# A change to a kernel

A Trainium2 kernel in raw Bass. Each change is traced through the code before it is run; then its result is given, and at the end why.

## The inputs

From the reference program:

~~~python
D_MODEL = 2048
BATCH = 1
SEQ = 256
DEPTH = 2
BLOCK_Q = 128
RMS_EPS = 1e-6
ROPE_THETA = 10000.0
MASK_VALUE = -1e30
DA_HEADS = 8
DA_QK_DIM = 128
DA_V_DIM = 2 * DA_QK_DIM
DA_WIDTH = DA_HEADS * DA_V_DIM
LAMBDA_STD = 0.1
SB_HEADS = 16
SB_HEAD_DIM = 128
SB_WIDTH = SB_HEADS * SB_HEAD_DIM
SEGMENT_SIZES = (
    2 * DA_HEADS * DA_QK_DIM,
    2 * DA_HEADS * DA_QK_DIM,
    DA_WIDTH,
    DA_WIDTH,
    SB_WIDTH,
    SB_WIDTH,
    SB_WIDTH,
    SB_WIDTH,
    D_MODEL,
    D_MODEL,
)
IN_COLS = sum(SEGMENT_SIZES)
N_META = 16
D_MIX = D_MODEL
CONV_W = D_MIX // 4
CONV_K = 31
HEAD_DIM = 64
N_HEADS = (D_MIX // 2) // HEAD_DIM
N_KV = 4
GROUP = N_HEADS // N_KV
ATT_W = N_HEADS * HEAD_DIM
KV_W = N_KV * HEAD_DIM
WINDOW = 128
BLOCK = 128
ROT_DIM = HEAD_DIM // 4
ROPE_THETA_2 = 500000.0
LRU_W = D_MIX // 4
LRU_HEADS = 8
LRU_HEAD_DIM = LRU_W // LRU_HEADS
LRU_CONV_K = 4
LRU_C = 8.0
IN_TOTAL = sum(IN_WIDTHS)
OUT_IN = CONV_W + ATT_W + LRU_W
LN_EPS = 1e-5
def setup_inputs(seed=0):
    out = dict(first_inputs(seed))
    for name, value in second_inputs(seed + 1).items():
        if name != "x":
            out[name + "_2"] = value
    return out
def setup_inputs(seed=0):
    import zlib
    import numpy as np
    out = dict(_drawn_inputs(seed))
    spreads = {}
    factors = {'norm_gain': 3.489,
     'qk_q_gain': 8.0,
     'qk_k_gain': 8.0,
     'lambda_k2': 7.725,
     'subln_gain': 8.0,
     'ln_in_g_2': 2.858,
     'conv_dw_b_2': 8.0,
     'conv_ln_g_2': 52.799,
     'conv_ln_b_2': 51.985,
     'conv_pw_b_2': 38.121,
     'attn_sinks_2': 45.672,
     'lru_conv_b_2': 8.0,
     'lru_ba_2': 200.0,
     'lru_bx_2': 64.0,
     'ln_in_b_2': 4.047}
    for name, (base, spread) in spreads.items():
        noise = np.random.default_rng([zlib.crc32(name.encode()), seed]).standard_normal(out[name].shape)
        drawn = base * np.exp(spread * noise) if base else spread * noise
        out[name] = __import__('jax').numpy.asarray(drawn.astype(out[name].dtype))
    for name, factor in factors.items():
        out[name] = (out[name] * factor).astype(out[name].dtype)
    return out
~~~

## The kernel

This version passes the check below. Parts that the changes do not touch are left out, as marked.

~~~python
from contextlib import ExitStack
import itertools
import math
import numpy as np
import concourse.bass as bass
from concourse import mybir
F32 = mybir.dt.float32
F32R = mybir.dt.float32r
ACT = mybir.ActivationFunctionType
ALU = mybir.AluOpType
AX = mybir.AxisListType
P = 128
DEPTH = 2
D = 2048
SEQ = 256
KC = D // P
# ... lines 17 to 30 left out
R_LAM = R_QK + 4 * P
R_SUBLN = R_LAM + 4 * P
R_COLS = R_SUBLN + 2 * P
# ... lines 34 to 52 left out
RAW_STEPS = [("shift", 4), ("shift", 5)] + [(step, m) for m in range(4) for step in ("shift", "scale")] + [("scale", 4), ("scale", 5)]
# ... lines 54 to 118 left out
def build_program(nc, weights, x_in, consts1, params1, kept1, rope1, meta_in, ln_in, consts2, params2,
                  mats2, rows2, out):
    with ExitStack() as ctx:
# ... lines 122 to 143 left out
        kept = mem.place("kept", [P, DEPTH, KC + 2])
# ... lines 145 to 164 left out
        par = mem.place("par", [P, R_COLS], at=qn_at)
# ... lines 166 to 174 left out
        subln = mem.place("subln", [P, 256])
# ... lines 176 to 178 left out
        set_loaded, cst_loaded, par_loaded = sem("set_loaded"), sem("cst_loaded"), sem("par_loaded")
        first_hi, first_lo = sem("first_hi"), sem("first_lo")
        const_set, scale_due = sem("const_set"), sem("scale_due")
        tables_ready, lam_dots, lam_exps, lam_ready = sem("tables_ready"), sem("lam_dots"), sem("lam_exps"), sem("lam_ready")
        x_ss, x_rstd = sem("x_ss"), sem("x_rstd")
# ... lines 184 to 291 left out
        def raw_done(step, m):
            return 2 + RAW_STEPS.index((step, m)) + 1
        def of_tokens(l, i):
            return FROM[l] if QUERY <= i < QUERY + 8 or i >= RGATE else 0
        def score_parts(l):
            return ((S1, S0), (S0, S_COLS)) + (() if FROM[l] else ((SMETA, S1),))
        def masking(l, c):
            parts = len(score_parts(l))
            each = [1, parts, 1, 1, 1, 1]
            count = sum(8 * (len(score_parts(m)) + 5) for m in range(l)) + sum(each) * c
            return list(itertools.accumulate(each, initial=count))[1:]
        def exps_made(l, c):
            return sum(8 * (2 * len(score_parts(m)) + 1) for m in range(l)) + (2 * len(score_parts(l)) + 1) * (c + 1)
        def scaled(l, c):
            return sum(16 * len(score_parts(m)) for m in range(l)) + 2 * len(score_parts(l)) * (c + 1)
        block = ctx.enter_context(nc.Block())
        n_halves = weights.shape[0]
        def kind_of(l, i, kind):
            return {"kind": kind, "l": l, "i": i, "k": 8 * l + i, "n": HEADS * l + i + (0 if kind == "DA" else 8)}
        def layer_steps(eng, l, first, step):
            first(kind_of(l, 0, "DA"))
            with eng.Fori(1, 8) as i:
                step(kind_of(l, i, "DA"), kind_of(l, i - 1, "DA"))
            step(kind_of(l, 0, "SB"), kind_of(l, 7, "DA"))
            with eng.Fori(1, 8) as i:
                step(kind_of(l, i, "SB"), kind_of(l, i - 1, "SB"))
            step(None, kind_of(l, 7, "SB"))
        def first_unit(this, prev):
            m = this or prev
            step_units = 2 * m["i"] + (0 if m["kind"] == "DA" else 16)
            return UNITS1 * m["l"] + step_units + (0 if this else 2)
        @block.sync
        def _(sp):
            def x_part(f):
                c = slice(256 * f, 256 * f + 256)
                sp.dma_start(X[:, :, c], x_in[:, c].rearrange("(t p) n -> p t n", p=P)).then_inc(x_loaded[f], 16)
            x_part(0)
            sp.dma_start(cst[:, C_ID:C_ID + P], consts1[:, C_ID:C_ID + P]).then_inc(set_loaded, 16)
            sp.dma_start(kept[:, :, :], kept1).then_inc(set_loaded, 16)
            for slot in range(RING):
                sp.dma_start(raw[:, slot, :], weights[slot]).then_inc(raw_loaded[slot], 16)
                x_part(slot + 1)
            for f in range(RING + 1, 8):
                x_part(f)
            with sp.Fori(1, n_halves // RING) as r:
                for slot in range(RING):
                    sp.wait_ge(split_ready, RING * r + (slot + 1 - RING))
                    sp.dma_start(raw[:, slot, :], weights[bass.ds(RING * r + slot, 1), :, :].rearrange("a p n -> p (a n)"))\
                      .then_inc(raw_loaded[slot], 16)
            for n, (t, j) in enumerate(OUT_ORDER):
                sp.wait_ge(out_copied2, n + 1)
                sp.dma_start(out[t * P:t * P + P, columns_of(j)], out_rows[:, t, columns_of(j)]).then_inc(out_stored, 16)
            sp.wait_ge(out_stored, 8 * 16)
        @block.gpsimd
        def _(pool):
            pool.memset(half_neg, -0.5).then_inc(const_set, 1)
            for f in range(8):
                pool.wait_ge(x_loaded[f], 16)
            pool.dma_start(cst[:, P:C_COLS], consts1[:, P:C_COLS]).then_inc(cst_loaded, 16)
            def scale(*operands):
                pool.sem_inc(scale_due, 1)
                return pool.tensor_scalar(*operands)
            def rsqrt_mean(out_, sums, tmp, count, var_sem, value, rs_sem):
                scale(tmp, sums, 1.0 / count, RMS_EPS, ALU.mult, ALU.add).then_inc(var_sem, 1)
                pool.wait_ge(var_sem, value)
                pool.tensor_tensor(out_, tmp, half_neg[:, 0:tmp.shape[1]], ALU.pow).then_inc(rs_sem, 1)
            def layer_start(l):
                pool.wait_ge(y_ready, 4 * l)
                pool.dma_start(par[:, :], params1[l]).then_inc(par_loaded, 16)
                pool.dma_start(ropeC[:, :, :, :], rope1[0]).then_inc(par_loaded, 16)
                pool.dma_start(ropeS[:, :, :, :], rope1[1]).then_inc(par_loaded, 16)
                pool.wait_ge(const_set, 2)
                def row_factors(value):
                    pool.wait_ge(x_ss, 2 * (l + 1))
                    rsqrt_mean(rstdx, ssx, x_tmp, D, tables_ready, value, x_rstd)
                    pool.wait_ge(x_rstd, 2 * l + 1)
                    scale(half_rstdx, rstdx, 0.5, None, ALU.mult).then_inc(x_rstd, 1)
                if l == 0:
                    row_factors(1)
                pool.wait_ge(par_loaded, 48 * (l + 1))
                pool.wait_ge(set_loaded, 32)
                for t in range(NT):
# ... lines 374 to 382 stand in the diff
            def rotate(m):
                pool.wait_ge(qk_evac, m["n"] + 1)
                pool.tensor_tensor(SQ[:, :, :, :], QK[:, :, :, :], QK[:, :, :, :], ALU.mult).then_inc(qk_sq, 1)
                pool.wait_ge(qk_sum, m["k"] + 1)
                rsqrt_mean(qk_rstd, qk_ss, qk_tmp, P, rotating, 8 * m["k"] + 1, qk_rs)
                q4 = [QK[:, t, :, :].rearrange("p (a m) d -> p a m d", a=2) for t in range(NT)]
                s4 = [SQ[:, t, :, :].rearrange("p (a m) d -> p a m d", a=2) for t in range(NT)]
                n4 = [QN[:, t, :, :].rearrange("p (a m) d -> p a m d", a=2) for t in range(NT)]
                for t in range(NT):
                    c = ropeC[:, t, :, :].unsqueeze(2).to_broadcast([P, 2, 2, P])
                    s = ropeS[:, t, :, :].unsqueeze(2).to_broadcast([P, 2, 2, P])
                    H = P // 2
                    pool.tensor_tensor(n4[t], q4[t], c, ALU.mult).then_inc(rotating, 1)
                    pool.tensor_tensor(s4[t][:, :, :, 0:H], q4[t][:, :, :, H:P], s[:, :, :, 0:H], ALU.mult).then_inc(rotating, 1)
                    pool.tensor_tensor(s4[t][:, :, :, H:P], q4[t][:, :, :, 0:H], s[:, :, :, H:P], ALU.mult).then_inc(rotating, 1)
                pool.wait_ge(rotating, 8 * m["k"] + 7)
                pool.tensor_tensor(QN[:, :, :, :], QN[:, :, :, :], SQ[:, :, :, :], ALU.add).then_inc(rotating, 1)
                pool.wait_ge(rotating, 8 * m["k"] + 8)
                pool.wait_ge(qk_rs, m["k"] + 1)
                r = qk_rstd.rearrange("p (t a) -> p t a", t=NT).unsqueeze(3).to_broadcast([P, NT, 4, P])
                pool.tensor_tensor(QN[:, :, :, :], QN[:, :, :, :], r, ALU.mult).then_inc(qn_ready, 1)
            def silu_z(m):
                z = VZ[:, :, 1, :]
                pool.wait_ge(z_tanh, m["n"] + 1)
                scale(ZG[:, :, :], TZ[:, :, :], 0.5, 0.5, ALU.mult, ALU.add).then_inc(z_half, 1)
                pool.wait_ge(z_half, m["n"] + 1)
                if m["kind"] == "DA":
                    pool.tensor_tensor(ZG[:, :, :], ZG[:, :, :], z, ALU.mult).then_inc(head_steps, 1)
                    pool.wait_ge(head_steps, 2 * m["k"] + 1)
                    g = subln[:, :].unsqueeze(1).to_broadcast([P, NT, 256])
                    pool.tensor_tensor(ZG[:, :, :], ZG[:, :, :], g, ALU.mult).then_inc(z_ready, 1)
                else:
                    pool.tensor_tensor(ZG[:, :, :], ZG[:, :, :], z, ALU.mult).then_inc(z_ready, 1)
            def head_norm(m):
                pool.wait_ge(o_sq, 2 * (m["k"] + 1))
                rsqrt_mean(o_rstd, o_ss, o_tmp, 256, head_steps, 2 * m["k"] + 2, o_rs)
            def step(this, prev):
                if prev:
                    silu_z(prev)
                    if prev["kind"] == "DA":
                        head_norm(prev)
                if this and this["kind"] == "DA":
                    rotate(this)
            for l in range(DEPTH):
                layer_start(l)
                layer_steps(pool, l, rotate, step)
                with pool.Fori(0, 4) as j:
                    for b in range(2):
                        pool.wait_ge(gate_tanh, 8 * l + 2 * j + b + 1)
                        scale(gate[b][:, :, :], gate[b][:, :, :], 0.5, 0.5, ALU.mult, ALU.add)\
                            .then_inc(gate_ready, 1)
            pool.wait_ge(y_ready, 4 * DEPTH)
            pool.wait_ge(yT_lo, 8 * DEPTH)
            pool.dma_start(cst2[:, :], consts2).then_inc(in2_loaded, 16)
            pool.dma_start(meta_rows[:, :], meta_in).then_inc(in2_loaded, 16)
            pool.dma_start(gin[:, :], ln_in).then_inc(in2_loaded, 16)
            for l in range(DEPTH):
                pool.dma_start(par2[l][:, :], params2[l]).then_inc(par2_loaded, 16)
            pool.dma_start(mat2[:, :], mats2[0]).then_inc(par2_loaded, 16)
            pool.memset(small2[:, :], 0.0).then_inc(set2, 1)
            pool.memset(ones_d[:, :], 1.0 / D).then_inc(set2, 1)
            pool.wait_ge(set2, 2)
            pool.memset(half2, -0.5).then_inc(set2, 1)
            pool.memset(small2[:, 2:3], 1.0).then_inc(set2, 1)
            pool.memset(V2[:, 2, :], 0.0).then_inc(set2, 1)
            pool.wait_ge(set2, 5)
            def prepare(l):
                pool.wait_ge(par2_loaded, 48 + 16 * l)
                done = [0]
                def chain(ins):
                    done[0] += 1
                    ins.then_inc(prep, 1)
                    pool.wait_ge(prep, PREP * l + done[0])
                lam = par2[l][:, R2_LAM:R2_LAM + 4]
                e, z, zz, poly, big = sp_t[1:6]
                chain(scale(hb, par2[l][:, R2_BA:R2_BA + 8], 0.5, None, ALU.mult))
                chain(scale(neg_sink, par2[l][:, R2_SINK:R2_SINK + 16], -1.0, None, ALU.mult))
                chain(scale(hb_ln, par2[l][:, R2_LNB:R2_LNB + 4], 0.5, None, ALU.mult))
                chain(scale(sp_t[0], lam, -1.0, None, ALU.mult))
                chain(scale(big, sp_t[0], 0.0, None, ALU.max))
                chain(scale(z, lam, 0.0, None, ALU.max))
                chain(pool.tensor_tensor(sp_t[0], big, z, ALU.add))
                pool.wait_ge(prep_exp, l + 1)
                chain(scale(z, e, 2.0, None, ALU.add))
                chain(scale(zz, half2.to_broadcast([P, 4]), 2.0, None, ALU.mult))
                chain(pool.tensor_tensor(z, z, zz, ALU.pow))
                chain(pool.tensor_tensor(z, e, z, ALU.mult))
                chain(pool.tensor_tensor(zz, z, z, ALU.mult))
                chain(scale(poly, zz, 1.0 / 17, None, ALU.mult))
                for n in (15, 13, 11, 9, 7, 5, 3):
                    chain(scale(poly, poly, 1.0 / n, None, ALU.add))
                    chain(pool.tensor_tensor(poly, poly, zz, ALU.mult))
                chain(scale(poly, poly, 1.0, 2.0, ALU.add, ALU.mult))
                chain(pool.tensor_tensor(poly, poly, z, ALU.mult))
                chain(pool.tensor_tensor(poly, poly, big, ALU.add))
                chain(scale(spl, poly, LRU_C, None, ALU.mult))
                chain(scale(neg_spl, spl, -1.0, None, ALU.mult))
                assert done[0] == PREP
            def cos_part(l, c):
                pool.wait_ge(tile_copied, 40 * l + MADE[QUERY + c])
                pool.wait_ge(q_ready, 3 * (8 * l + c))
                k = FROM[l]
                pool.tensor_tensor(Qc[:, k:TOK], PJ[:, QUERY + c, k:TOK], cst2[:, E_COS + k:E_COS + TOK], ALU.mult).then_inc(q_cos, 1)
            prepare(0)
            for l in range(DEPTH):
                for c in range(8):
                    cos_part(l, c)
                if l + 1 < DEPTH:
                    pool.wait_ge(pw_ready, 4 * (l + 1))
                    pool.dma_start(mat2[:, :], mats2[l + 1]).then_inc(par2_loaded, 16)
                    prepare(l + 1)
            pool.wait_ge(tile_ready, 56 * LAST + 40)
            pool.dma_start(GB_rows[:, :, :].rearrange("p a n -> p (a n)"), rows2).then_inc(in2_loaded, 16)
        @block.scalar
        def _(act):
            def split(u, a, b):
                for s in range(a, b):
                    unit, slot, again = u + s // HALVES, s % RING, s % HALVES // RING
                    act.wait_ge(raw_loaded[slot], 16 * (2 * unit + again + 1))
                    if slot < RING - 1:
                        act.wait_ge(split_free[slot], 2 * unit + again)
                    elif again:
                        act.wait_ge(split_free[slot], unit + 1)
                    else:
                        act.wait_ge(acc_ready, unit)
                    act.activation(w_hi[:, slot, :], raw[:, slot, :], ACT.Copy).then_inc(hi_ready, 1)
            def split2(n):
                use, slot = HALVES * U2 + n, n % RING
                act.wait_ge(raw_loaded[slot], 16 * (use // RING + 1))
                if n >= RING:
                    of, count = RELEASED[n - RING]
                    act.wait_ge(tile_ready if of is None else split_free[of], count)
                elif slot < RING - 1:
                    act.wait_ge(split_free[slot], 2 * U2)
                else:
                    act.wait_ge(acc_ready, U2)
                act.activation(w_hi[:, slot, :], raw[:, slot, :], ACT.Copy).then_inc(hi_ready, 1)
            def h_hi(l, f):
                act.wait_ge(hT_turned, 8 * l + f + 1)
                for c in (2 * f, 2 * f + 1):
                    ins = act.activation(hT[0][:, c, :], work[:, f % 4, c % 2 * SEQ:(c % 2 + 1) * SEQ], ACT.Copy,
                                         scale=kept[:, l, c:c + 1])
                ins.then_inc(hT_hi, 1)
            def square_x(t):
                act.activation(rows[:, t, :], X[:, t, :], ACT.Square, accum_out=ssx[:, t:t + 1]).then_inc(x_ss, 1)
            def layer_start(l):
                u = UNITS1 * l
                if l == 0:
                    act.wait_ge(const_set, 2)
                    act.activation(small[:, 90:91], U[:, 0, 0:1], ACT.Copy)
                    act.wait_ge(set_loaded, 32)
                    act.wait_ge(raw_loaded[0], 16)
                    act.activation(w_hi[:, 0, 0:512], raw[:, 0, 0:512], ACT.Copy).then_inc(first_hi, 1)
                    h_hi(l, 0)
                    act.activation(w_hi[:, 0, 512:HALF], raw[:, 0, 512:HALF], ACT.Copy).then_inc(hi_ready, 1)
                    for f in range(1, 8):
                        split(u, f, f + 1)
                        h_hi(l, f)
                        if f in (5, 6):
                            for part in range(8):
                                act.wait_ge(x_loaded[part], 16)
                            square_x(f - 5)
                else:
                    split(u, 0, 6)
                    h_hi(l, 6)
                    h_hi(l, 7)
                    split(u, 6, 8)
            def first_step(m):
                l = m["l"]
                u = UNITS1 * l
                split(u, 8, 10)
                if l:
# ... lines 555 to 560 stand in the diff
                split(u, 12, 14)
                act.wait_ge(lam_dots, 2 * (l + 1))
                act.activation(lam_exp, lam_dot, ACT.Exp).then_inc(lam_exps, 1)
                if l == 0:
                    act.wait_ge(cst_loaded, 16)
                    act.activation(tri[:, :], cst[:, C_NEGTRI:C_NEGTRI + 2 * P], ACT.Copy)
                split(u, 14, 16)
            def evac_vz(m):
                u = first_unit(m, None) + 1
                act.wait_ge(acc_ready, u + 1)
                for t in range(NT):
                    ins = act.activation(VZ[:, t, :, :].rearrange("p a n -> p (a n)"), acc[:, 2 + t, :], ACT.Copy,
                                         scale=rstdx[:, t:t + 1])
                ins.then_inc(vz_evac, 1)
                act.wait_ge(vz_evac, m["n"] + 1)
                act.activation(TZ[:, :, :], VZ[:, :, 1, :], ACT.Tanh, scale=0.5).then_inc(z_tanh, 1)
            def evac_qk(m):
                u = first_unit(m, None)
                act.wait_ge(acc_ready, u + 1)
                for t in range(NT):
                    ins = act.activation(QK[:, t, :, :].rearrange("p a n -> p (a n)"), acc[:, t, :], ACT.Copy,
                                         scale=rstdx[:, t:t + 1])
                ins.then_inc(qk_evac, 1)
            def copy_qkT(m):
                act.wait_ge(qkT_turned, m["n"] + 1)
                scale = 1.0 if m["kind"] == "DA" else P ** -0.5
                act.activation(QT[:, 0:2, :], work[:, 0, :].rearrange("p (a n) -> p a n", a=2), ACT.Copy, scale=scale)\
                    .then_inc(qkT_copied, 1)
                act.activation(QT[:, 2:4, :], work[:, 1, :].rearrange("p (a n) -> p a n", a=2), ACT.Copy)\
                    .then_inc(qkT_copied, 1)
            def softmax(m):
                act.wait_ge(maxed, 2 * (m["k"] + 1))
                for a in range(2):
                    for t, (lo, hi) in enumerate(((0, 256), (256, 384))):
                        c = 2 * t + a
                        act.activation(SM[:, a, lo:hi], SM[:, a, lo:hi], ACT.Exp, bias=neg_max[:, c:c + 1],
                                       accum_out=psums[:, c:c + 1]).then_inc(probs, 1)
            def softplus(m):
                k = m["k"]
                act.wait_ge(scored, m["n"] + 1)
                act.activation(SM[:, :, :], work[:, 2:4, 0:384], ACT.Abs).then_inc(sp_steps, 1)
                act.wait_ge(sp_steps, 2 * k + 1)
                act.activation(SM[:, :, :], SM[:, :, :], ACT.Exp, scale=-1.0).then_inc(sp_steps, 1)
                act.wait_ge(sp_steps, 2 * k + 2)
                act.activation(SM[:, :, :], SM[:, :, :], ACT.Ln, bias=1.0).then_inc(sp_ln, 1)
            def softplus_hi(m):
                act.wait_ge(sp_sum, 2 * m["k"] + 2)
                act.activation(sm_hi[:, :, :], SM[:, :, :], ACT.Copy).then_inc(sp_hi, 1)
            def stick_weights(m):
                act.wait_ge(w_arg, m["k"] + 1)
                act.activation(MX[:, :, :], MX[:, :, :], ACT.Exp).then_inc(w_ready, 1)
            def square_o(m):
                act.wait_ge(av_ready, m["n"] + 1)
                for t in range(NT):
                    act.activation(SM[:, t, 0:256], work[:, 1, 256 * t:256 * t + 256], ACT.Square,
                                   accum_out=o_ss[:, t:t + 1]).then_inc(o_sq, 1)
            def u_hi(m):
                act.wait_ge(uT_turned, m["n"] + 1)
                dst = (uaT if m["kind"] == "DA" else ubT)[0]
                act.activation(dst[:, bass.ds(2 * m["i"], 2), :], work[:, 0, :].rearrange("p (c n) -> p c n", c=2), ACT.Copy)\
                    .then_inc(uT_hi, 1)
            def step(this, prev):
                u = first_unit(this, prev)
                if prev:
                    split(u, 0, 4)
                    evac_vz(prev)
                split(u, 4, 5)
                if prev:
                    copy_qkT(prev)
                split(u, 5, 7)
                if prev:
                    (softmax if prev["kind"] == "DA" else softplus)(prev)
                split(u, 7, 8)
                if prev and prev["kind"] == "SB":
                    softplus_hi(prev)
                late = prev and prev["kind"] == "SB"
                split(u, 8, 11)
                if late:
                    stick_weights(prev)
                split(u, 11, 12)
# ... lines 641 to 657 left out
            def y_hi(l, f):
                act.wait_ge(yT_turned, 8 * l + f + 1)
                act.activation(uaT[0][:, 2 * f:2 * f + 2, :], work[:, f % 4, :].rearrange("p (c n) -> p c n", c=2), ACT.Copy)\
# ... lines 661 to 668 left out
            for l in range(DEPTH):
                layer_start(l)
                layer_steps(act, l, first_step, step)
# ... lines 672 to 694 left out
            def evac_in(f):
                act.wait_ge(turned2, f + 1)
                act.activation(F[:, 2 * f:2 * f + 2, META:TOK], work[:, f, :].rearrange("p (c n) -> p c n", c=2), ACT.Copy)\
# ... lines 698 to 704 left out
            def gain_columns(q):
                g = gains(q)
                act.activation(h2[0][:, :, TOK], g[:, 0:KC], ACT.Copy, scale=-1.0)
                act.activation(h2[0][:, :, TOK + 1], g[:, KC:2 * KC], ACT.Copy).then_inc(f_hi, 1)
            def raw_high(q, a, b):
                k = FROM[q - 1] if q else 0
                for c in range(a, b):
                    act.activation(h2[0][:, c, k:TOK], F[:, c, k:TOK], ACT.Copy, scale=gains(q)[:, c:c + 1]).then_inc(f_hi, 1)
# ... lines 713 to 721 left out
            act.activation(F[:, :, 0:META], work[:, 2, 0:KC * META].rearrange("p (c n) -> p c n", c=KC), ACT.Copy).then_inc(in_raw, 1)
# ... lines 723 to 756 left out
            def high_pairs(q, n, split_to):
                for p in range(KC // 2):
# ... lines 759 to 767 left out
                    act.activation(h2[0][:, 2 * p:2 * p + 2, 0:TOK], F[:, 2 * p:2 * p + 2, :], ACT.Copy).then_inc(f_hi, 2)
# ... lines 769 to 784 left out
            def copy_tile(l, t):
# ... lines 786 to 791 left out
                elif CVAL <= i < CVAL + 4 or i >= RGATE:
                    act.activation(PJ[:, i, k:TOK], src, ACT.Copy, scale=0.5).then_inc(tile_copied, 1)
                else:
                    act.activation(PJ[:, i, k:TOK], src, ACT.Copy).then_inc(tile_copied, 1)
# ... lines 796 to 803 left out
            def normalise(l, c):
                act.wait_ge(attending, masking(l, c)[5])
                for q, (lo, hi) in enumerate(score_parts(l)):
                    for a in range(2):
                        x, i = SS[:, a, lo:hi], 2 * q + a
                        act.activation(x, x, ACT.Copy, scale=rec2[:, i:i + 1]).then_inc(normed, 1)
            def copy_pt(l, c):
                act.wait_ge(p_turned, 8 * l + c + 1)
                act.activation(PT[:, :, :], work[:, 1:3, 0:384], ACT.Copy).then_inc(pt_copied, 1)
                for a in range(2):
                    act.activation(PTm[:, a, FROM[l]:TOK], work[:, 3 * a, FROM[l]:TOK], ACT.Copy).then_inc(pt_copied, 1)
            def copy_o(l, c):
                act.wait_ge(o_ready, 8 * l + c + 1)
                act.activation(PJ[:, QUERY + c, FROM[l]:TOK], work[:, 0, FROM[l]:TOK], ACT.Copy).then_inc(o_copied, 1)
# ... lines 818 to 829 left out
            def alpha_pair(p):
# ... lines 831 to 833 left out
                act.activation(f, f, ACT.Copy, scale=ALPHA).then_inc(post_alpha, 1)
# ... lines 835 to 837 left out
            def after(l, g):
# ... lines 839 to 850 left out
                if g == 19:
                    act.wait_ge(v2_turned, l + 1)
                    act.activation(V2[:, 0:2, :], work[:, 0, :].rearrange("p (t n) -> p t n", t=2), ACT.Copy).then_inc(v2_copied, 1)
                    act.wait_ge(set2, 5)
                    act.activation(V2[0:META, 2, :], work[0:META, 1, 0:256], ACT.Copy).then_inc(v2_copied, 1)
# ... lines 856 to 887 left out
                if g == 71:
                    act.wait_ge(attn_out, 2 * l + 1)
                    act.activation(PJr[:, QUERY:QUERY + 4, k:TOK], AG[0][:, :, k:TOK], ACT.Copy).then_inc(y2_hi, 1)
# ... lines 891 to 898 left out
                if g == 78:
                    act.wait_ge(lru_y, l + 1)
                    act.activation(PJr[:, RX:RX + 4, k:TOK], RG[:, :, k:TOK], ACT.Copy).then_inc(y2_hi, 1)
# ... lines 902 to 909 left out
                if g == 82:
                    act.wait_ge(attn_out, 2 * (l + 1))
                    act.activation(PJr[:, QUERY + 4:QUERY + 8, k:TOK], AG[1][:, :, k:TOK], ACT.Copy).then_inc(y2_hi, 1)
                if g == 84:
                    silu(l, 3, CG, CGATE + 3)
                if g in (85, 86):
                    a = 2 * (g - 85)
                    act.wait_ge(pw_gated, 4 * l + a + 2)
                    act.activation(PJr[:, CVAL + a:CVAL + a + 2, k:TOK], PJ[:, CGATE + a:CGATE + a + 2, k:TOK], ACT.Copy).then_inc(y2_hi, 1)
# ... lines 919 to 958 left out
            act.activation(rs2[:, 0:P], cst2[:, E_ID:E_ID + P], ACT.Copy, scale=nmr[:, 1:2]).then_inc(post_shift, 1)
        @block.vector
        def _(dve):
# ... lines 962 to 967 left out
            def h_lo(l, f):
                dve.wait_ge(hT_hi, 8 * l + f + 1)
                for c in (2 * f, 2 * f + 1):
                    ins = dve.scalar_tensor_tensor(
                        hT[1][:, c, :], work[:, f % 4, c % 2 * SEQ:(c % 2 + 1) * SEQ],
                        kept[:, l, c:c + 1], hT[0][:, c, :], ALU.mult, ALU.subtract)
# ... lines 974 to 993 left out
            def first_step(m):
# ... lines 995 to 997 left out
                dve.wait_ge(par_loaded, 48 * (l + 1))
                for a in range(2):
                    q = par[:, R_LAM + 2 * P * a:R_LAM + 2 * P * a + P]
                    k = par[:, R_LAM + 2 * P * a + P:R_LAM + 2 * P * (a + 1)]
# ... lines 1002 to 1007 left out
                dve.tensor_scalar(neg_lam, lam_exp[:, 1:2], lam_exp[:, 0:1], kept[:, l, KC:KC + 1],
# ... lines 1009 to 1071 left out
            def step(this, prev):
# ... lines 1073 to 1122 left out
            for l in range(DEPTH):
                layer_start(l)
                layer_steps(dve, l, first_step, step)
# ... lines 1126 to 1291 left out
            def raw_steps(l, a, b):
                for step, m in RAW_STEPS[a:b]:
                    o = PJ[:, IN_TILES[m], :]
                    if step == "shift":
# ... lines 1296 to 1632 left out
        def _(pe):
# ... lines 1634 to 1749 left out
            def step(this, prev):
# ... lines 1751 to 1793 left out
            for l in range(DEPTH):
                layer_steps(pe, l, first_step, step)
# ... lines 1796 to 2162 left out
    scale = np.array([P ** -0.5, 1.0], np.float32)
# ... lines 2164 to 2276 left out
~~~

## The check

Each version is built for the chip and then run in the instruction-level simulator with its race detector on. The run must end, and the outputs must be finite and agree with the reference within bounds. A version can fail by a data race, a semaphore race, a deadlock, NaN or inf, wrong values, a read of memory that it has not written, or a refusal by the build. The simulator fills memory that was never written with NaN and refuses most reads of bytes that still belong to an earlier tile.

## Change 1, to the kernel above

~~~diff
--- before.py
+++ after.py
@@ -374,9 +374,9 @@
                     for c, table in enumerate((ropeC, ropeS)):
                         gains = par[:, R_QK + 2 * P * c:R_QK + 2 * P * (c + 1)].rearrange("p (a n) -> p a n", a=2)
                         pool.tensor_tensor(table[:, t, :, :], table[:, t, :, :], gains, ALU.mult).then_inc(tables_ready, 1)
-                scale(subln[:, :], par[:, R_SUBLN:R_SUBLN + 256], kept[:, l, KC + 1:KC + 2], None,
-                                   ALU.mult).then_inc(tables_ready, 1)
                 if l:
+                    scale(subln[:, :], par[:, R_SUBLN:R_SUBLN + 256], kept[:, l, KC + 1:KC + 2], None,
+                                       ALU.mult).then_inc(tables_ready, 1)
                     row_factors(6 * (l + 1))
                 else:
                     pool.wait_ge(tables_ready, 6)
@@ -555,6 +555,11 @@
                     act.wait_ge(x_added, 4 * l)
                     for t in range(NT):
                         square_x(t)
+                else:
+                    act.wait_ge(x_rstd, 2)
+                    act.wait_ge(par_loaded, 48)
+                    act.activation(subln[:, :], par[:, R_SUBLN:R_SUBLN + 256], ACT.Copy, scale=kept[:, 0, KC + 1:KC + 2])\
+                       .then_inc(tables_ready, 1)
                 split(u, 10, 12)
                 act.wait_ge(x_rstd, 2 * l + 2)
                 evac_qk(m)
~~~

### Trace

1. Hunk by hunk.
 - Hunk 1 (pool, `layer_start`): the `scale(subln, par, kept...)` that increments `tables_ready` moves under `if l:`. Layer 0 loses one pool instruction, and one `pool.sem_inc(scale_due, 1)` inside `scale`.
 - Hunk 2 (act, `first_step`): at l = 0 there are two new waits, `x_rstd >= 2` and `par_loaded >= 48`. An ACTIVATE Copy then runs `par[:, R_SUBLN:R_SUBLN+256]` -> `subln` with scale `kept[:, 0, KC+1:KC+2]` and +1 on `tables_ready`.

2. Count of `tables_ready`, layer 0. `rsqrt_mean(..., tables_ready, 1, x_rstd)` adds 1, giving 1. The loop over NT = 2 row tiles and 2 tables adds 4, giving 5. ACT adds 1, giving 6, and pool's `pool.wait_ge(tables_ready, 6)` is met only when all six have arrived. Layer 1 adds 4 tables (10), subln (11) and the variance step (12), which matches `row_factors(6 * (l + 1))` = 12. The totals agree with before.

3. Could ACT's +1 satisfy pool's earlier `wait_ge(tables_ready, 1)` in place of pool's own variance increment? That would be a semaphore race. ACT first waits for `x_rstd >= 2`. The first `x_rstd` increment belongs to the `pow`, issued after the wait for 1. The second belongs to the half-scale, issued after `pool.wait_ge(x_rstd, 1)`. ACT's increment therefore always follows that wait, and `act.wait_ge(x_rstd, 2)` is the line that rules the race out.

4. Are the new waits themselves met by unique increments? `x_rstd` has two increments in layer 0. The third needs `x_ss >= 4`, which comes from `square_x` in ACT's own layer-1 `first_step`, later on the same queue. `par_loaded` gets three DMA increments of 16 = 48 in layer 0, so 48 means all three landed. The next set follows `pool.wait_ge(y_ready, 4)`, at the end of the layer. No partial DMA count can meet either wait.

5. Does a cycle arise, with pool waiting on ACT for the sixth increment? ACT reaches the new lines after `layer_start` and `split(u, 8, 10)`. `x_rstd` = 2 needs `x_ss >= 2`, from `square_x(0)` and `square_x(1)` at f = 5 and 6, earlier on ACT. It also needs `const_set >= 2`, which ACT itself has already passed. `par_loaded` comes from DMAs that pool issues before any wait on ACT, since `y_ready >= 0` is trivial. `split(u, 8, 10)` waits on raw loads from sp and on `split_free` from PE's use of the first weights. The bodies of PE and DVE `first_step` are mostly left out; the printed DVE lines need `par_loaded` and `hT_hi`, not pool's rotation. Pool then goes on to `rotate`, which needs `qk_evac`, after the new ACTIVATE on ACT. No cycle appears.

6. `par` is placed `at=qn_at`, so it shares bytes with QN. Can pool's `rotate` write QN while ACT still reads the `par` gains? The first QN write is in `rotate(m)`, after layer 0's `wait_ge(tables_ready, 6)`. That count includes ACT's completion increment, so the read has ended. The layer-1 DMA into `par` lies later still on pool.

7. Who reads `subln` in layer 0? `silu_z` on pool, `g = subln[:, :]...`, in later steps, so after the same wait for 6. Layer 1's pool rewrite also comes after that wait and after pool's own reads, behind `y_ready` and the semaphore chain. No other printed line touches `subln`.

8. `kept` read by ACT: `act.wait_ge(set_loaded, 32)` stands in ACT's layer-0 `layer_start`, and the two DMAs total 32. Column KC+1 = 17 lies within KC+2 = 18.

9. Legality and value. The operands are SBUF, 256 columns, with a `[P,1]` scale pointer, the form `h_hi` already uses with `kept[:, l, c:c+1]`. The Trainium skill's page on ScalarE activation LUTs gives func(scale * in + bias), so Copy yields gain times factor, the same product as the pool multiply.

10. The lost `scale_due` increment: does some engine wait on that count? Every printed use is `pool.sem_inc(scale_due, 1)`; the printed pool and ACT code has no wait on it. Large parts of DVE and PE are left out, so a wait there stays unseen, and no finding rests on it. Other waiters on `tables_ready` are unseen too, though its totals are unchanged.

11. Weighing. The riskiest new access is ACT's read of `par` under QN's bytes, closed by `pool.wait_ge(tables_ready, 6)`. The riskiest semaphore point is the second incrementer of `tables_ready`, closed by `act.wait_ge(x_rstd, 2)`. The residual doubt is the `scale_due` count. The forecast is a pass.

Verdict before the run: it passes the check (chance of passing: 85 in 100).

### Result

The version passed the check. It also gave the right result on a Trainium2 chip.

## Why change 1 passed

A near version read memory that it had not written, or went out of bounds:

~~~text
RuntimeError: Attempt to read data for sbuf tensor par_81 (id: 38) accessed memory that's potentially conflicting with
  - SQ_76 (line 112, 
~~~

From that version to this one:

~~~diff
--- before.py
+++ after.py
@@ -376,15 +376,8 @@
                         pool.tensor_tensor(table[:, t, :, :], table[:, t, :, :], gains, ALU.mult).then_inc(tables_ready, 1)
                 if l:
-                    scale_subln(l)
+                    scale(subln[:, :], par[:, R_SUBLN:R_SUBLN + 256], kept[:, l, KC + 1:KC + 2], None,
+                                       ALU.mult).then_inc(tables_ready, 1)
                     row_factors(6 * (l + 1))
                 else:
-                    pool.wait_ge(tables_ready, 5)
-            def scale_subln(l):
-                scale(subln[:, :], par[:, R_SUBLN:R_SUBLN + 256], kept[:, l, KC + 1:KC + 2], None,
-                                   ALU.mult).then_inc(tables_ready, 1)
-            def first_rotate(m):
-                rotate(m)
-                if m["l"] == 0:
-                    scale_subln(0)
                     pool.wait_ge(tables_ready, 6)
             def rotate(m):
@@ -433,5 +426,5 @@
             for l in range(DEPTH):
                 layer_start(l)
-                layer_steps(pool, l, first_rotate, step)
+                layer_steps(pool, l, rotate, step)
                 with pool.Fori(0, 4) as j:
                     for b in range(2):
@@ -563,4 +556,9 @@
                     for t in range(NT):
                         square_x(t)
+                else:
+                    act.wait_ge(x_rstd, 2)
+                    act.wait_ge(par_loaded, 48)
+                    act.activation(subln[:, :], par[:, R_SUBLN:R_SUBLN + 256], ACT.Copy, scale=kept[:, 0, KC + 1:KC + 2])\
+                       .then_inc(tables_ready, 1)
                 split(u, 10, 12)
                 act.wait_ge(x_rstd, 2 * l + 2)
~~~

The risky access is ACT's late read of `par[:, R_SUBLN:R_SUBLN + 256]`. `par` is placed `at=qn_at`, over buffers that `rotate` overwrites. Pool issues the layer-0 `rotate` only after `pool.wait_ge(tables_ready, 6)`. The six are 1 variance step, 4 tables and ACT's completion, so the `subln` copy has finished before the first write to `SQ` or `QN`.

The near version waited for only 5, ran `rotate(m)`, and read `par` afterwards in `scale_subln(0)`. Its message names `par_81` and `SQ_76`: the read met bytes that `SQ` had taken. `R_SUBLN` is `R_QK + 8 * P`, at least 1024 columns in, and `QN` holds 2 x 4 x 128 = 1024 elements per partition. The conflict with `SQ` therefore fits the columns, though the placement of `SQ` is left out. This version puts the read before `rotate` through the count.

ACT's increment cannot meet pool's earlier wait for 1, because `act.wait_ge(x_rstd, 2)` needs increments issued after it. `act.wait_ge(par_loaded, 48)` covers all three DMAs, and full counts mean landed data, as the Trainium skill's DMA page says. The deciding rule, that a read must end before its bytes are reused, comes from the message and the code.

The trace in hindsight. The forecast was right. Step 6 decided it: the wait for 6 includes ACT's completion, so `rotate` starts after the read. Step 11 is false in "ACT's read of `par` under QN's bytes": `QN` spans 1024 elements and `R_SUBLN` begins at column 1024 or later, and the near message names `SQ`. The same wait also guards the `SQ` write, which step 6 did not examine. The counts 1, 5, 6, 10, 11 and 12 recompute correctly. Steps 5 and 10 left PE, DVE and possible `scale_due` waiters partly unseen; the simulator and chip runs finished, so the lost increment stalled neither run.

To carry over. When a read of an overlaid buffer moves to another engine, find every later buffer over those exact columns and check that a completion count including the read precedes each one's first write.
